# A change to a kernel

A Trainium2 kernel in raw Bass. Each change is traced through the code before it is run; then its result is given, and at the end why.

## The inputs

From the reference program:

~~~python
D_MODEL = 2048
BATCH = 1
SEQ = 512
DEPTH = 2
N_MIXERS = 2
ROPE_THETA = 500000.0
NORM_EPS = 1e-6
BLOCK = 128
POS_OFFSET_MAX = 1024
NEG_INF = -1e30
MLA_HEADS = 16
MLA_Q_RANK = 512
MLA_KV_RANK = 512
MLA_NOPE = 128
MLA_ROPE = 64
MLA_V = 128
MLA_WIDTH = MLA_HEADS * MLA_V
MLA_IN = MLA_Q_RANK + MLA_KV_RANK + MLA_ROPE + MLA_WIDTH
SWA_Q_HEADS = 32
SWA_KV_HEADS = 4
SWA_GROUP = SWA_Q_HEADS // SWA_KV_HEADS
SWA_HEAD_DIM = 64
SWA_WINDOW = 128
SWA_ROPE_DIM = SWA_HEAD_DIM // 4
SWA_WIDTH = SWA_Q_HEADS * SWA_HEAD_DIM
SWA_KV_WIDTH = SWA_KV_HEADS * SWA_HEAD_DIM
SWA_IN = SWA_WIDTH + 2 * SWA_KV_WIDTH + SWA_WIDTH
N_MLA = (DEPTH + 1) // 2
N_SWA = DEPTH // 2
DEPTH_2 = 1
CHUNK = 64
D_MIX = D_MODEL
SB_WIDTH = D_MIX // 2
LRU_WIDTH = D_MIX - SB_WIDTH
SB_HEAD_DIM = 128
SB_HEADS = SB_WIDTH // SB_HEAD_DIM
LRU_BLOCKS = 8
LRU_BLOCK_DIM = LRU_WIDTH // LRU_BLOCKS
CONV_WIDTH = 4
LRU_C = 8.0
Q_BLOCK = 128
EPS = 1e-6
D_IN = 4 * SB_WIDTH + 2 * LRU_WIDTH
def setup_inputs(seed=0):
    out = dict(first_inputs(seed))
    for name, value in second_inputs(seed + 1).items():
        if name != "x":
            out[name + "_2"] = value
    return out
def setup_inputs(seed=0):
    import zlib
    import numpy as np
    out = dict(_drawn_inputs(seed))
    spreads = {}
    factors = {'layer_norm': 3.785,
     'mla_q_norm': 8.0,
     'mla_kv_norm': 7.579,
     'swa_sinks': 6.419,
     'norm_gain_2': 5.326,
     'q_norm_gain_2': 8.0,
     'k_norm_gain_2': 8.0,
     'conv_b_2': 9.647,
     'lru_b_a_2': 64.0,
     'lru_b_x_2': 64.0}
    for name, (base, spread) in spreads.items():
        noise = np.random.default_rng([zlib.crc32(name.encode()), seed]).standard_normal(out[name].shape)
        drawn = base * np.exp(spread * noise) if base else spread * noise
        out[name] = __import__('jax').numpy.asarray(drawn.astype(out[name].dtype))
    for name, factor in factors.items():
        out[name] = (out[name] * factor).astype(out[name].dtype)
    return out
~~~

## The kernel

This version passes the check below. Parts that the changes do not touch are left out, as marked.

~~~python
from contextlib import ExitStack
import numpy as np
import concourse.bass as bass
from concourse import mybir
from concourse.alu_op_type import AluOpType as ALU
F32 = mybir.dt.float32
F32R = mybir.dt.float32r
I32 = mybir.dt.int32
ACT = mybir.ActivationFunctionType
AX = mybir.AxisListType
P = 128
S = 512
# ... lines 13 to 40 left out
PHASES = {"load": (1, 0, 0), "in": (1, 1, 9), "mla": (H1 + 1, H1, 2), "out1": (KC // 2 - 1, KC // 2, 2),
# ... lines 42 to 62 left out
BEFORE = {1: ("mla", H1, 0), 2: ("swa", PAIRS, 1), 3: ("stick", H3, 5)}
# ... lines 64 to 66 left out
PLAIN_LAST = 2
# ... lines 68 to 171 left out
        self.eng, self.me, self.sems, self.steps = eng, me, sems, steps
# ... lines 173 to 190 left out
def first_pieces(phases):
    at, found = 0, []
    for name, (_, units, tiles) in PHASES.items():
        if name in phases:
            found.append(PIECES * at)
        at += units * tiles
    return found
FIRST_OUTPUT_PIECES = first_pieces(OUTPUTS)
class Tile:
    def __init__(self, phase, i, k=0, odd=None):
        at = 0
        for name, (_, units, tiles) in PHASES.items():
            if name == phase:
                break
            at += units * tiles
# ... lines 206 to 286 left out
def build(nc, x, positions, sinks, params, consts, w, out):
# ... lines 288 to 291 left out
    with ExitStack() as ctx:
# ... lines 293 to 332 left out
            q_stack_a = sb("q_stack_a", [P, S], F32R, scope)
            kn_hi, kn_lo = sb("kn_hi", [P, S], F32R, scope), sb("kn_lo", [P, S], F32R, scope)
            with ExitStack() as early:
                angle, early_b = sb("angle", [P, S], F32, early), sb("early_b", [P, S], F32, early)
            v_hi, v_lo = sb("v_hi", [P, NB, 2 * V1], F32R, scope), sb("v_lo", [P, NB, 2 * V1], F32R, scope)
            prob = sb("prob", [P, NB * (NB + 1) // 2 * P], F32, scope)
            pT_hi, pT_lo = sb("pT_hi", [P, PT_STEP * 3 + S], F32R, scope), sb("pT_lo", [P, PT_STEP * 3 + S], F32R, scope)
            gate, th = square[:, 0, :], root
            scaled_table, acc_q, acc_kv = prob[:, 0:S], acc, prob[:, S:2 * S]
            c_raw = y_out
            top, minus, total, inv = (sb(n, [P, NB], F32, scope) for n in ("top", "minus", "total", "inv"))
            q_scale, root_tok, rstd_tok = sb("q_scale", [P, NB], F32, scope), sb("root_tok", [P, 2 * NB], F32, scope), sb("rstd_tok", [P, 2 * NB], F32, scope)
            rope_sin = sb("rope_sin", [P, S], F32, scope)
            pos_i, pos_f = early_b[:, :].bitcast(I32), prob[:, 0:S]
            HALF = ROPE1 // 2
            q_cos, q_sin, qr, kn = square[:, 1, :], prob[:, 0:S], prob[:, S:2 * S], prob[:, 0:S]
            k_sum, k_low, kt_hi, kt_lo = angle, early_b[0:ROPE1, :], q_stack_a, qn_lo
        with ExitStack() as scope:
            s_con = sb("s_con", [P, NSCON], F32, scope)
            s_dup = sb("s_dup", [P, 4 * P], F32R, scope)
            s_k_hi, s_k_lo = sb("s_k_hi", [P, KV2, S], F32R, scope), sb("s_k_lo", [P, KV2, S], F32R, scope)
            s_v_hi, s_v_lo = sb("s_v_hi", [P, NB, KV2 * HD2], F32R, scope), sb("s_v_lo", [P, NB, KV2 * HD2], F32R, scope)
            pair = sb("pair", [P, NB, 2, HD2], F32R, scope)
            s_y_low, s_y_sum = sb("s_y_low", [P, 2, S], F32, scope), sb("s_y_sum", [P, S], F32, scope)
            pairk_hi, pairk_lo = sb("pairk_hi", [P, S], F32R, scope), sb("pairk_lo", [P, S], F32R, scope)
            s_sinks = sb("s_sinks", [P, 2, H2], F32, scope)
            s_q, s_q_a, s_q_b = sb("s_q", [P, S], F32, scope), sb("s_q_a", [P, S], F32R, scope), sb("s_q_b", [P, S], F32R, scope)
            s_prob = sb("s_prob", [P, 2, 2 * S], F32, scope)
            s_pT_hi, s_pT_lo = sb("s_pT_hi", [P, 2 * 7 * P], F32R, scope), sb("s_pT_lo", [P, 2 * 7 * P], F32R, scope)
            s_y = sb("s_y", [P, 2, S], F32, scope)
            s_minus, s_total, s_sinkexp, s_inv = (sb(n, [P, 2, NB], F32, scope) for n in (
                "s_minus", "s_total", "s_sinkexp", "s_inv"))
            s_q_scale, s_sink = sb("s_q_scale", [P, NB], F32, scope), sb("s_sink", [P, 2, 2], F32, scope)
            s_cos, s_sin = sb("s_cos", [P, S], F32, scope), sb("s_sin", [P, S], F32, scope)
            s_gate, s_spin, s_th = square[:, 0, :], square[:, 1, :], root
            s_pos_i, s_pos_f = rope_table[:, :].bitcast(I32), s_q
        with ExitStack() as scope:
            d_con = sb("d_con", [P, 2 * P], F32, scope)
            d_strict, d_strict01 = d_con[:, 0:P], d_con[:, P:2 * P]
            d_q, d_q_hi, d_q_lo = sb("d_q", [P, S], F32, scope), sb("d_q_hi", [P, S], F32R, scope), sb("d_q_lo", [P, S], F32R, scope)
            d_k, d_k_hi, d_k_lo = sb("d_k", [P, S], F32, scope), sb("d_k_hi", [P, S], F32R, scope), sb("d_k_lo", [P, S], F32R, scope)
            d_v, d_v_hi, d_v_lo = sb("d_v", [P, S], F32, scope), sb("d_v_hi", [P, S], F32R, scope), sb("d_v_lo", [P, S], F32R, scope)
            d_abs, d_log, d_prob = (sb(n, [P, NB * (NB + 1) // 2 * P], F32, scope) for n in ("d_abs", "d_log", "d_prob"))
            d_pT_hi, d_pT_lo = sb("d_pT_hi", [P, PT_STEP * 3 + S], F32R, scope), sb("d_pT_lo", [P, PT_STEP * 3 + S], F32R, scope)
            d_w_hi, d_w_lo = sb("d_w_hi", [P, 2, P], F32R, scope), sb("d_w_lo", [P, 2, P], F32R, scope)
            d_ones = sb("d_ones", [P, P], F32R, scope)
            with ExitStack() as late:
                y_lru = sb("y_lru", [P, H3 - 1, S], F32, late)
            d_xc_hi, d_xc_lo = sb("d_xc_hi", [P, S], F32R, scope), sb("d_xc_lo", [P, S], F32R, scope)
            d_x, d_xc = sb("d_x", [P, S + CONV - 1], F32, scope), sb("d_xc", [P, S], F32, scope)
            d_r, d_i, d_a = (sb(n, [P, S], F32, scope) for n in ("d_r", "d_i", "d_a"))
            d_silu_s, d_silu_l = sb("d_silu_s", [P, S], F32, scope), sb("d_silu_l", [P, S], F32, scope)
            d_gl, d_thl = sb("d_gl", [P, S], F32, scope), sb("d_thl", [P, S], F32, scope)
            d_y = sb("d_y", [P, 2, S], F32, scope)
            d_w = sb("d_w", [P, 2, P], F32, scope)
            d_rate, d_half_a, d_half_x, d_t, d_u, d_z, d_z2 = (
                sb(n, [P, H3], F32, scope) for n in ("d_rate", "d_half_a", "d_half_x", "d_t", "d_u", "d_z", "d_z2"))
            d_gq = sb("d_gq", [P, 1], F32, scope)
            d_gate, d_th, d_sq = square[:, 0, :], root, square[:, 1, :]
        pp = [ctx.enter_context(nc.psum_tensor(f"pp{i}", [P, S], F32)) for i in range(2)]
        ps = [ctx.enter_context(nc.psum_tensor(f"ps{i}", [P, S], F32)) for i in range(3)]
        pt = [ctx.enter_context(nc.psum_tensor(f"pt{i}", [P, S], F32)) for i in range(2)]
        po = ctx.enter_context(nc.psum_tensor("po", [P, S], F32))
        def sem(name):
            return ctx.enter_context(nc.semaphore(name))
        sems = {e: sem(f"{n}_steps") for e, n in zip(ENGINES, ("tensor", "scalar", "vector", "gpsimd", "scalar_side", "vector_side"))}
        s_raw = [sem(f"raw{i}") for i in range(RAW)]
        s_ukv = sem("raw_ukv")
        s_hi, s_lo, s_used = sem("pieces_hi"), sem("pieces_lo"), sem("pieces_used")
        s_lru, s_ylru, s_dcon, s_pos, s_scon, s_par, s_const, s_spill, s_ystore, s_xfirst, s_out = (
            sem(n) for n in ("lru_weights", "y_lru_stored", "d_const", "pos", "s_const", "params", "const", "x_spilled", "y_stored", "x_first", "out"))
        s_xload = [sem(f"x_loaded{n}") for n in range(2)]
        s_yhi, s_yhi_g, s_ylo_g, s_ylo_v = sem("y_hi"), sem("y_hi_gpsimd"), sem("y_lo_gpsimd"), sem("y_lo_vector")
        s_turned = [sem(f"gathered_half{half}") for half in range(2)]
        s_values = [sem(f"values_half{half}") for half in range(2)]
        s_first = [[sem(f"first{k}_{p}") for p in range(PIECES)] for k in range(2)]
        s_x = [sem(f"x{n}") for n in range(len(X_GROUPS))]
        s_yload = [sem(f"y_loaded{n}") for n in range(4)]
        s_block = {b: sem(f"block{b}") for b in ("11", "12", "21", "22")}
        s_wsum, s_whi, s_wlo, s_product = sem("weight_sums"), sem("weights_hi"), sem("weights_lo"), sem("products_done")
# ... lines 413 to 418 stand in the diff
        def sc(name):
            s = CONST[name]
            return s_con[:, s.start - NCON:s.stop - NCON]
        def g(name, n):
            return par[:, PARAM[name].start + n:PARAM[name].start + n + 1]
        last_y = y_whole[:, KC - 1, :]
        QR, KN, QN = range(3)
        VALUES = range(2)
        def up_piece_of(tile, kind):
            return kind + 1 if tile.odd else kind
        def up_parts(tile):
            r = raw[:, tile.slot, :]
            if tile.odd:
                return (r[:, 0:RC * NOPE].rearrange("p (c n) -> p c n", c=RC),
                        r[:, RC * NOPE:4 * RC * NOPE].rearrange("p (c n) -> p c n", c=RC))
            return (r[:, 0:2 * RC * P].rearrange("p (c n) -> p c n", c=RC),
                    r[:, 2 * RC * P:3 * RC * P].rearrange("p (c n) -> p c n", c=RC))
        def weight_dmas(tile):
            i, k = tile.i, tile.k
            dst = raw[:, tile.slot, :]
            if tile.phase == "mla" and k == 1:
                nq, nk = NOPE + ROPE1, NOPE + V1
                uq = w["mla_w_uq"].rearrange("(c p) n -> p c n", p=P)
                ukv = w["mla_w_ukv"].rearrange("(c p) n -> p c n", p=P)
                first, second = up_parts(tile)
                if tile.odd:
                    return [(second[:, :, nk:nk + V1], ukv[:, :, bass.ds((i - 1) * nk + NOPE, V1)], s_ukv),
                            (first, uq[:, :, bass.ds(i * nq, NOPE)], s_raw[tile.slot]),
                            (second[:, :, 0:nk], ukv[:, :, bass.ds(i * nk, nk)], s_ukv)]
                return [(first[:, :, 0:nq], uq[:, :, bass.ds(i * nq, nq)], s_raw[tile.slot]),
                        (first[:, :, nq:nq + ROPE1], uq[:, :, bass.ds((i + 1) * nq + NOPE, ROPE1)], s_ukv),
                        (second, ukv[:, :, bass.ds(i * nk, NOPE)], s_ukv)]
            name, col = {
                "in": ("mla_w_in", min(k * P, C_KROPE - P // 2)),
                "mla": ("mla_w_in", C_GATE1 + i * P),
                "out1": ("mla_w_out", (i * 2 + k) * P),
                "kv": ("swa_w_in", C_K2 + k * P),
                "swa": ("swa_w_in", (i * P if k == 0 else C_GATE2 + i * P)),
                "out2": ("swa_w_out", (i * 2 + k) * P),
                "stick": ("w_in_2", (STICK_TILES[k % 6] * H3 + i) * P),
                "out3": ("w_out_2", (i * 2 + k) * P),
            }[tile.phase]
            return [(dst.rearrange("p (c n) -> p c n", c=KC),
                     w[name].rearrange("(c p) n -> p c n", p=P)[:, :, bass.ds(col, P)], s_raw[tile.slot])]
        def load_piece(eng, tile, p):
            piece = slice(p * PIECE, (p + 1) * PIECE)
            eng.dma_start(raw[:, tile.slot, piece], w["mla_w_in_first"][tile.k, :, piece]).then_inc(s_first[tile.k][p], 16)
        def load_tile(eng, tile):
            if tile.has(RAW):
                eng.wait_ge(s_lo, tile.raw_free())
            for dst, src, s in weight_dmas(tile):
                eng.dma_start(dst, src).then_inc(s, 16)
        def raw_piece(tile, p):
            r = raw[:, tile.slot, :]
            if tile.phase == "mla" and tile.k == 1:
                first, second = up_parts(tile)
                if tile.odd and p in VALUES:
                    return second[:, 2 * p:2 * p + 2, NOPE:NOPE + 2 * V1]
                if tile.odd:
                    return [second[:, :, 0:NOPE], first][p - len(VALUES)]
                return [first[:, :, NOPE:2 * NOPE], second, first[:, :, 0:NOPE]][p]
            if tile.phase == "out3":
                p = (p + PIECES // 2) % PIECES
            chunks = r[:, p * PIECE:(p + 1) * PIECE].rearrange("p (c n) -> p c n", n=P)
            return chunks[:, :, ROPE1:P] if stacked(tile, p) else chunks
        def split(buf, tile, p):
            n = 2 * V1 if tile.phase == "mla" and tile.k == 1 and tile.odd and p in VALUES else P
            return buf[:, tile.piece_slot(p), :].rearrange("p (c n) -> p c n", n=n)
        def hi(q, tile, p):
            if tile.at < 2:
                q.eng.wait_ge(s_first[tile.at][p], 16)
            elif p == 0:
                q.eng.wait_ge(s_raw[tile.slot], tile.loaded())
                if tile.phase == "mla" and tile.k == 1:
                    q.eng.wait_ge(s_ukv, lin(32, 32, tile.i))
            if tile.has(SPLIT // PIECES):
                q.eng.wait_ge(s_used, tile.slot_free(p))
            dst = split(w_hi, tile, p)
            if stacked(tile, p):
                dst = dst[:, :, 0:ROPE1]
# ... lines 499 to 516 left out
        def multiply(q, tile, p, psum, a_hi, a_lo, chunk, start, stop, before=lambda chunk: None,
                     chunks=range(PIECE // P), counted=1):
# ... lines 519 to 529 left out
        def multiply_tile(q, tile, psum, before=lambda chunk: None):
# ... lines 531 to 543 left out
        def loop(eng, a, b, step=1):
# ... lines 545 to 600 left out
        def load_y(q, n, part):
            attention, units, last = BEFORE[n]
            stores = sum(BEFORE[m][1] - 1 for m in range(1, n)) + (4 * part + 4 if n < 3 and part < 3 else units - 1)
            q.eng.wait_ge(s_ystore, 16 + 16 * stores)
            q.eng.wait_ge(s_used, Tile(attention, units - 1, last).used(part))
            chunks = slice(4 * part, min(4 * part + 4, KC - 1))
            q.eng.dma_start(y_whole[:, chunks, :], y_dram[chunks].rearrange("c p s -> p c s")).then_inc(s_yload[part], 16)
        def attention_dmas(q, phase, n):
            units, tiles = PHASES[phase][1:]
# ... lines 610 to 626 left out
            if phase == "mla":
                with loop(q.eng, 2, units - 1, 2) as i:
                    unit(i, True, False)
                    unit(i + 1, True, True)
            else:
                unit(2, False)
                with loop(q.eng, 3, units) as i:
                    unit(i, True)
            load_tile(q.eng, Tile(f"out{n}", 0, 0))
            if phase == "mla":
                gather(units - 1)
            load_tile(q.eng, Tile(f"out{n}", 0, 1))
            if phase == "swa":
                store_y(q, phase, units - 1, units - 3, "V.y_prev")
            for part in range(3):
                load_y(q, n, part)
            store_y(q, phase, units - 1, units - 2)
            if n == 1:
                q.eng.wait_ge(*q.at("V.qn_lo", body=units - 1, phase=phase))
                q.eng.dma_start(s_pos_i, positions.to_broadcast([P, S])).then_inc(s_pos, 16)
                q.eng.wait_ge(*q.at("T.s0", body=units, phase=phase))
                q.eng.dma_start(s_sinks[:, 0, :], sinks.to_broadcast([P, H2])).then_inc(s_pos, 16)
        def stick_dmas(q):
            units = PHASES["stick"][1]
            def lru_weights(i):
                if not (isinstance(i, int) and i == 0):
                    q.eng.wait_ge(*q.at("V.w_lo", body=i - 1, phase="stick"))
                for n, name in enumerate(("lru_w_a_2", "lru_w_x_2")):
                    q.eng.dma_start(d_w[:, n, :], w[name][bass.ds(i, 1)].rearrange("o i j -> (o i) j")).then_inc(s_lru, 16)
            def store(i, attention, lru):
                if attention:
                    q.eng.wait_ge(*q.at("V.y", body=i, phase="stick"))
                    q.eng.dma_start(y_dram[i - 1 + H3], d_y[:, 0, :]).then_inc(s_ystore, 16)
                if lru:
                    q.eng.wait_ge(*q.at("V.y_lru", body=i, phase="stick"))
                    q.eng.dma_start(y_dram[i], d_y[:, 1, :]).then_inc(s_ylru, 16)
            def unit(i, attention, lru):
                first = isinstance(i, int) and i == 0
                if not first:
                    for k in range(2):
                        load_tile(q.eng, Tile("stick", i, k))
                lru_weights(i)
                if not first:
                    store(i - 1, attention, lru)
                for k in range(2, 6):
                    if k == 3 and not first:
                        q.eng.wait_ge(*q.at("V.v_turned", body=i - 1, phase="stick"))
                        gather_dmas(q, P, range(QUADS), s_values)
                    if k == 5 and not first:
                        q.eng.wait_ge(*q.at("V.turned", body=i, phase="stick"))
                        gather_dmas(q, SLOTS, SYNC_BANDS)
                    load_tile(q.eng, Tile("stick", i, k))
            unit(0, False, False)
            unit(1, False, True)
            with loop(q.eng, 2, units) as i:
                unit(i, True, True)
            load_tile(q.eng, Tile("out3", 0, 0))
            q.eng.wait_ge(*q.at("V.y_lru", body=units - 1, phase="stick"))
            q.eng.wait_ge(s_ylru, 16 * (H3 - 1))
            q.eng.dma_start(y_lru[:, 0:H3 - 1, :], y_dram[0:H3 - 1].rearrange("c p s -> p c s")).then_inc(s_yload[0], 16)
            store(units - 1, True, False)
            load_tile(q.eng, Tile("out3", 0, 1))
            load_y(q, 3, 2)
        def output_dmas(q, n, after):
            phase = f"out{n}"
            load_tile(q.eng, Tile(phase, 1, 0))
            load_y(q, n, 3)
            load_tile(q.eng, Tile(phase, 1, 1))
            q.eng.wait_ge(*q.at("V.y", phase=BEFORE[n][0], body=BEFORE[n][1]))
            if n > 1:
                q.eng.wait_ge(s_spill, 16 * 4 * (n - 1))
            def old_x(a, b):
                return x_chunks(a, b) if n == 1 else x_dram[a:b].rearrange("c p s -> p c s")
            q.eng.dma_start(xT[:, 0:2, :], old_x(0, 2)).then_inc(s_xfirst, 16)
            units = PHASES[phase][1]
            if n == LAYERS:
                strassen_dmas(q, old_x)
                return
            q.eng.dma_start(xT[:, 2:KC // 2, :], old_x(2, KC // 2)).then_inc(s_xload[0], 16)
            def unit(i):
                for k in range(2):
                    load_tile(q.eng, Tile(phase, i, k))
                if isinstance(i, int) and i == 2:
                    q.eng.dma_start(xT[:, KC // 2:KC, :], old_x(KC // 2, KC)).then_inc(s_xload[1], 16)
            unit(2)
            unit(3)
            with loop(q.eng, 4, units) as i:
                unit(i)
            if n < LAYERS:
                for k in range(2):
                    load_tile(q.eng, Tile(after, 0, k))
        def store_out(q, i, k):
            if i < PLAIN_LAST:
# ... lines 720 to 726 stand in the diff
                k, rows = int(b[0]) - 1, (1 - (int(b[1]) - 1)) * HALF_K
                src = w["w_out_2"].rearrange("(c p) n -> p c n", p=P)[:, rows:rows + HALF_K, (2 * i + k) * P:(2 * i + k + 1) * P]
                q.eng.dma_start(raw_block(b).rearrange("p (c n) -> p c n", n=P), src).then_inc(s_block[b], 16)
            q.eng.dma_start(xT[:, HALF_K:KC - 1, :], y_dram[HALF_K:KC - 1].rearrange("c p s -> p c s")).then_inc(s_ycopy, 16)
            q.eng.wait_ge(s_lo, Tile("out3", PLAIN_LAST - 1, 1).count(PIECES - 1))
            for b in ("11", "12", "21", "22"):
                block(PLAIN_LAST, b)
            q.eng.dma_start(xT[:, 2:KC // 2, :], old_x(2, KC // 2)).then_inc(s_xload[0], 16)
            store_out(q, 0, 0)
            store_out(q, 0, 1)
            for i in range(PLAIN_LAST, units):
                first = i == PLAIN_LAST
                if i + 1 < units:
                    if first:
                        q.eng.wait_ge(s_wlo, split_of(i, "s4"))
                        block(i + 1, "12")
                    q.eng.wait_ge(s_wsum, wsum_of(i, "s2"))
                    q.eng.wait_ge(s_wsum, wsum_of(i, "s3"))
                    block(i + 1, "11")
                    q.eng.wait_ge(s_wlo, split_of(i, "s3"))
                    block(i + 1, "21")
                    if not first:
                        q.eng.wait_ge(s_wlo, split_of(i, "s4"))
                        block(i + 1, "12")
                    q.eng.wait_ge(s_wlo, split_of(i, "22"))
                    block(i + 1, "22")
                if first:
                    q.eng.wait_ge(s_tlo, 4)
                    q.eng.dma_start(xT[:, HALF_K:KC, :], old_x(HALF_K, KC)).then_inc(s_xload[1], 16)
                    store_out(q, 1, 0)
                    store_out(q, 1, 1)
                if i + 1 < units:
                    store_out(q, i, 0)
                    store_out(q, i, 1)
            for product, k, half in (("12", 0, 0), ("s3", 1, 1), ("s4", 0, 1), ("22", 1, 0)):
# ... lines 762 to 769 stand in the diff
            load_x(q.eng, 0)
            load_x(q.eng, 1)
            def x_hi(chunks):
                for j in chunks:
                    x_arrived(q, j)
                    copy_hi(q, act_hi[:, j, :], xT[:, j, :], f"hi{j}", g("g1", j))
            q.eng.wait_ge(*q.at("G.zero"))
            q.eng.activation(square[:, 1, 0:1], acc[:, 0:1], ACT.Copy)
            q.eng.wait_ge(s_par, 16)
            x_hi((0,))
            for part in range(4):
                hi(q, Tile("in", 0, 0), part)
                x_hi(range(4 * part if part else 1, 4 * part + 4))
                hi(q, Tile("in", 0, 1), part)
            for n in range(2 * PIECES):
                hi(q, Tile("in", 0, 2 + n // PIECES), n % PIECES)
                squared(q, 2 * n)
                squared(q, 2 * n + 1)
        def squared(q, j):
            q.eng.wait_ge(*q.at(f"V.lo{j}"))
            q.eng.activation(xT[:, j, :], xT[:, j, :], ACT.Square).then_inc(*q.did(f"sq{j}"))
        def load_V(q):
            q.body("load", 0)
            def x_lo(chunks):
                for j in chunks:
                    q.eng.wait_ge(*q.at(f"A.hi{j}"))
                    q.eng.scalar_tensor_tensor(act_lo[:, j, :], xT[:, j, :], g("g1", j), act_hi[:, j, :].bitcast(F32),
                                               ALU.mult, ALU.subtract).then_inc(*q.did(f"lo{j}"))
            q.eng.memset(kn_hi[:, :].bitcast(F32), 0.0).then_inc(*q.did("zeros"))
            x_lo((0,))
            for part in range(4):
                lo(q, Tile("in", 0, 0), part)
                x_lo(range(4 * part if part else 1, 4 * part + 4))
                lo(q, Tile("in", 0, 1), part)
            for n in range(2 * PIECES):
                lo(q, Tile("in", 0, 2 + n // PIECES), n % PIECES)
                if n == 1:
                    q.eng.wait_ge(s_const, 32)
                    q.eng.tensor_copy(pos_f, pos_i).then_inc(*q.did("pos"))
                if n:
                    sum_V(q, 2 * n - 2)
                    sum_V(q, 2 * n - 1)
            sum_V(q, KC - 2)
            sum_V(q, KC - 1)
        def sum_V(q, j):
            if j == 0:
                return
            q.eng.wait_ge(*q.at(f"A.sq{j}"))
            if j > 1:
                q.eng.wait_ge(*q.at(f"V.sum{j - 1}"))
            q.eng.tensor_tensor(acc[:, :], xT[:, 0, :] if j == 1 else acc[:, :], xT[:, j, :],
                                ALU.add).then_inc(*q.did(f"sum{j}"))
        def angles_V(q, psum, freq, cos_arg, sin_arg, tmp):
            for n, arg in enumerate((cos_arg, sin_arg)):
                angle_V(q, n, psum, freq, arg, tmp, c("turns2", n), c("phase2", n))
        def angle_V(q, n, psum, freq, arg, tmp, turns, phase):
            two_pi = 2 * np.pi
            c1 = 6.28125
            c2 = float(np.float32(np.round((two_pi - c1) * 2 ** 20) / 2 ** 20))
            c3 = two_pi - c1 - c2
            magic = 1.5 * 2 ** 23
            q.eng.tensor_scalar(arg, psum, freq, 1 / two_pi, ALU.mult, ALU.mult).then_inc(*q.did(f"a{n}0"))
            q.eng.wait_ge(*q.at(f"{q.me}.a{n}0"))
            q.eng.tensor_scalar(tmp, arg, turns, magic, ALU.add, ALU.add).then_inc(*q.did(f"a{n}1"))
            q.eng.wait_ge(*q.at(f"{q.me}.a{n}1"))
            q.eng.tensor_scalar(tmp, tmp, -magic, None, ALU.add).then_inc(*q.did(f"a{n}2"))
            q.eng.wait_ge(*q.at(f"{q.me}.a{n}2"))
            q.eng.tensor_scalar(arg, psum, freq, None, ALU.mult).then_inc(*q.did(f"a{n}3"))
            q.eng.wait_ge(*q.at(f"{q.me}.a{n}3"))
            q.eng.scalar_tensor_tensor(arg, tmp, -c1, arg, ALU.mult, ALU.add).then_inc(*q.did(f"a{n}4"))
            q.eng.wait_ge(*q.at(f"{q.me}.a{n}4"))
            q.eng.scalar_tensor_tensor(arg, tmp, -c2, arg, ALU.mult, ALU.add).then_inc(*q.did(f"a{n}5"))
            q.eng.wait_ge(*q.at(f"{q.me}.a{n}5"))
            q.eng.scalar_tensor_tensor(arg, tmp, -c3, arg, ALU.mult, ALU.add).then_inc(*q.did(f"a{n}6"))
            q.eng.wait_ge(*q.at(f"{q.me}.a{n}6"))
            q.eng.tensor_scalar(arg, arg, phase, 3.14159250, ALU.add, ALU.min).then_inc(*q.did(f"a{n}7"))
            q.eng.wait_ge(*q.at(f"{q.me}.a{n}7"))
            q.eng.tensor_scalar(arg, arg, -3.14159250, None, ALU.max).then_inc(*q.did(f"r{n}"))
            q.eng.wait_ge(*q.at(f"{q.me}.r{n}"))
        def load_G(q):
# ... lines 850 to 1316 left out
        def pipelined(q, body, phase, after, lookahead=True):
            units = PHASES[phase][1]
            if not lookahead:
                body(q, 0, True, False)
                body(q, 1, True, True)
                with loop(q.eng, 2, units - 1) as i:
                    body(q, i, True, True)
                body(q, units - 1, True, True)
                body(q, units, False, True)
# ... lines 1326 to 1328 left out
            with loop(q.eng, 2, units - 1) as i:
                body(q, i, True, True, Tile(phase, i + 1, 0))
            body(q, units - 1, True, True, after)
            body(q, units, False, True, None)
# ... lines 1333 to 1347 left out
        def y_hi(q, n, chunks):
            for j in chunks:
                if j == KC - 1:
                    attention, units, _ = BEFORE[n]
                    q.eng.wait_ge(*q.at("V.y", phase=attention, body=units))
# ... lines 1353 to 1389 left out
        def by_turns(q, phase, i, before, a=0):
# ... lines 1391 to 1398 left out
        def products_of(i):
            return FIRST_PRODUCTS if i == PLAIN_LAST else PRODUCTS
        def split_of(i, product):
            return len(PRODUCTS) * (i - PLAIN_LAST) + products_of(i).index(product) + 1
        def wsum_of(i, s):
            return len(SUMS) * (i - PLAIN_LAST) + (FIRST_SUMS if i == PLAIN_LAST else SUMS).index(s) + 1
        def new_of(i, product):
            return 4 * (i - PLAIN_LAST) + [p for p in products_of(i) if p in ("12", "s3", "s4", "22")].index(product) + 1
# ... lines 1407 to 1421 left out
        def strassen_T(q):
            for i in range(PLAIN_LAST, KC // 2):
                n, first = i - PLAIN_LAST, i == PLAIN_LAST
# ... lines 1425 to 1455 left out
        def y_sum_hi(q, t):
# ... lines 1457 to 1459 left out
            if t == 4:
                q.eng.wait_ge(s_used, Tile("out3", PLAIN_LAST - 1, 1).used(1))
# ... lines 1462 to 1480 left out
            q.eng.tensor_tensor(again, act_hi[:, KC - 1, :].bitcast(F32), act_lo[:, KC - 1, :].bitcast(F32), ALU.add).then_inc(s_ycopy, 1)
            q.eng.wait_ge(s_ycopy, 17)
            q.eng.tensor_tensor(after[:, 0:last, :], after[:, 0:last, :], y_lru[:, :, late], ALU.subtract)
            q.eng.tensor_tensor(after[:, last, :], after[:, last, :], d_y[:, 1, late], ALU.subtract).then_inc(s_tsum, 1)
            y_sum_lo(q, 1)
            q.eng.wait_ge(s_tlo, 1)
            q.eng.wait_ge(s_tsum, 2)
            q.eng.tensor_tensor(chain[:, 0:last, :], after[:, 0:last, :], y_lru[:, :, early], ALU.add)
            q.eng.tensor_tensor(chain[:, last, :], after[:, last, :], d_y[:, 1, early], ALU.add).then_inc(s_tsum, 1)
            q.eng.wait_ge(s_tsum, 3)
            q.eng.tensor_tensor(before, before, chain, ALU.subtract).then_inc(s_tsum, 1)
        def split_hi(q, i, product):
            g = split_of(i, product) - 1
            if g < len(RING):
                q.eng.wait_ge(s_used, Tile("out3", PLAIN_LAST - 1, 1).used(g))
            else:
                q.eng.wait_ge(s_product, g - len(RING) + 1)
            n = i - PLAIN_LAST
            if product[0] == "s":
                q.eng.wait_ge(s_wsum, wsum_of(i, product))
            else:
                q.eng.wait_ge(s_block[product], 16 * (n + 1))
            q.eng.activation(ring_of(i, product, w_hi), weights_of(product), ACT.Copy).then_inc(s_whi, 1)
        def weight_sums(q, i, *wanted):
            n = i - PLAIN_LAST
            for s in wanted:
                if s == "s1":
                    q.eng.wait_ge(s_block["21"], 16 * (n + 1))
                    q.eng.wait_ge(s_block["22"], 16 * (n + 1))
                    if n:
                        q.eng.wait_ge(s_wlo, split_of(i - 1, "s2"))
                    m = q.eng.tensor_tensor(w_sum, raw_block("21"), raw_block("22"), ALU.add)
                if s == "s3":
                    q.eng.wait_ge(s_block["11"], 16 * (n + 1))
                    q.eng.wait_ge(s_wsum, wsum_of(i, "s1"))
                    m = q.eng.tensor_tensor(raw_block("21"), raw_block("11"), raw_block("21"), ALU.subtract)
                if s == "s2":
                    q.eng.wait_ge(s_wlo, split_of(i, "s1"))
                    m = q.eng.tensor_tensor(w_sum, w_sum, raw_block("11"), ALU.subtract)
                if s == "s4":
                    q.eng.wait_ge(s_wlo, split_of(i, "12"))
                    q.eng.wait_ge(s_wsum, wsum_of(i, "s2"))
                    m = q.eng.tensor_tensor(raw_block("12"), raw_block("12"), w_sum, ALU.subtract)
                m.then_inc(s_wsum, 1)
        def split_lo(q, i, product):
            q.eng.wait_ge(s_whi, split_of(i, product))
            q.eng.tensor_tensor(ring_of(i, product, w_lo), weights_of(product), ring_of(i, product, w_hi).bitcast(F32),
                                ALU.subtract).then_inc(s_wlo, 1)
        def strassen_A(q):
            y_sum_hi(q, 1)
            y_sum_hi(q, 3)
            split_hi(q, PLAIN_LAST, "11")
            y_sum_hi(q, 2)
            split_hi(q, PLAIN_LAST, "12")
            y_sum_hi(q, 4)
            split_hi(q, PLAIN_LAST, "s1")
            split_hi(q, PLAIN_LAST, "s4")
            multiplied(q, Tile("out3", 1, 0))
            q.eng.activation(x_new(1, 0), output_bank(1, 0)[:, :], ACT.Copy).then_inc(s_unit1, 1)
            for i in range(PLAIN_LAST, KC // 2):
                n = i - PLAIN_LAST
                q.eng.wait_ge(s_product, split_of(i, "11"))
                if n:
                    q.eng.wait_ge(s_oldsum, 4 * (n - 1) + 1)
                    q.eng.wait_ge(s_sums, 3 * (n - 1) + 1)
                q.eng.activation(p1_sum, product_bank("11"), ACT.Copy).then_inc(s_part, 1)
                for product in products_of(i)[4:]:
                    split_hi(q, i, product)
                if i + 1 < KC // 2:
                    for product in PRODUCTS[0:4]:
                        split_hi(q, i + 1, product)
        def strassen_V(q):
            def scale_old(i):
                if i == HALF_K // 2:
                    q.eng.wait_ge(s_xload[1], 16 * LAYERS)
                for k in range(2):
                    old = xT[:, 2 * i + k, :]
                    m = q.eng.scalar_tensor_tensor(old, old, g("gf", 2 * i + k), rstd_f[:, :], ALU.mult, ALU.mult)
                m.then_inc(s_old, 1)
            def new(i, product, k, cols, sums):
# ... lines 1561 to 1567 stand in the diff
                n, first, more = i - PLAIN_LAST, i == PLAIN_LAST, i + 1 < KC // 2
                if first:
                    split_lo(q, i, "s2")
                    weight_sums(q, i, "s3")
                    y_sum_lo(q, 3)
                split_lo(q, i, "s3")
                if first:
                    y_sum_lo(q, 4)
                    split_lo(q, i, "22")
                    q.body("out3", 1)
                    q.eng.wait_ge(s_xload[0], 16 * LAYERS)
                    x_V(q, LAYERS, 1, 0)
                    x_V(q, LAYERS, 1, 1)
                    scale_old(i)
                new(i, "12", 0, early, 1)
                if not first:
                    split_lo(q, i, "s4")
                    split_lo(q, i, "22")
                q.eng.wait_ge(s_product, split_of(i, "s2"))
                q.eng.wait_ge(s_part, n + 1)
                if n:
                    q.eng.wait_ge(s_oldsum, 4 * n)
                q.eng.tensor_tensor(q_sum, product_bank("s2"), p1_sum, ALU.add).then_inc(s_sums, 1)
                q.eng.wait_ge(s_sums, 3 * n + 1)
                q.eng.tensor_tensor(u_sum, product_bank("s1"), q_sum, ALU.add).then_inc(s_sums, 1)
                if more:
                    scale_old(i + 1)
                    split_lo(q, i + 1, "11")
                if first:
                    new(i, "s4", 0, late, 2)
                new(i, "s3", 1, late, 3 if first else 2)
                q.eng.tensor_tensor(q_sum, product_bank("s3"), q_sum, ALU.add).then_inc(s_sums, 1)
                if more:
                    weight_sums(q, i + 1, "s1")
                    split_lo(q, i + 1, "12")
                if not first:
                    new(i, "s4", 0, late, 3)
                if more:
                    weight_sums(q, i + 1, "s3")
                    split_lo(q, i + 1, "s1")
                    weight_sums(q, i + 1, "s2")
                new(i, "22", 1, early, 4)
                if more:
                    weight_sums(q, i + 1, "s4")
                    split_lo(q, i + 1, "s2")
        def strassen_G(q):
            def add(i, k, cols, part):
                old = xT[:, 2 * i + k, cols]
                q.eng.tensor_tensor(old, old, part, ALU.add).then_inc(s_oldsum, 1)
            early, late = slice(0, HALF_S), slice(HALF_S, S)
            for i in range(PLAIN_LAST, KC // 2):
                n = i - PLAIN_LAST
                q.eng.wait_ge(s_part, n + 1)
                q.eng.wait_ge(s_old, n + 1)
                add(i, 0, early, p1_sum)
                q.eng.wait_ge(s_sums, 3 * n + 2)
                for k in (0, 1) if i == PLAIN_LAST else (1, 0):
                    add(i, k, late, u_sum)
                q.eng.wait_ge(s_sums, 3 * n + 3)
                add(i, 1, early, q_sum)
        def output_T(q, n):
            phase = f"out{n}"
            def unit(i, a=0):
                q.body(phase, i)
                by_turns(q, phase, i, lambda k: q.eng.wait_ge(*q.at(f"V.x{k}", i - 1)), a)
            q.body(phase, 0)
            if n == LAYERS:
                multiply(q, Tile(phase, 1, 0), 0, output_bank(1, 0), act_hi, act_lo, 0, True, False, counted=0)
                early_output(q, n, EARLY, 2 * PIECES, range(3, PIECE // P), 2)
                unit(1, 1)
            else:
                early_output(q, n, EARLY, 2 * PIECES)
                unit(1)
            if n == LAYERS:
                strassen_T(q)
                return
            with loop(q.eng, 2, PHASES[phase][0]) as i:
                unit(i)
        def x_new(i, k):
            return (acc, root)[k][:, :] if i == 1 else square[:, k, :]
        def output_A(q, n):
            phase, units = f"out{n}", PHASES[f"out{n}"][1]
# ... lines 1650 to 1680 left out
        def output_V(q, n):
# ... lines 1682 to 1702 left out
            if n == LAYERS:
                y_sums_V(q)
                split_lo(q, PLAIN_LAST, "11")
                split_lo(q, PLAIN_LAST, "12")
                weight_sums(q, PLAIN_LAST, "s1")
                split_lo(q, PLAIN_LAST, "s1")
                weight_sums(q, PLAIN_LAST, "s2", "s4")
                split_lo(q, PLAIN_LAST, "s4")
# ... lines 1711 to 1718 left out
        def x_V(q, n, i, k):
# ... lines 1720 to 1726 left out
            dst, src = x_new(i, k) if n == LAYERS else old, output_bank(i, k)[:, :]
# ... lines 1728 to 2895 left out
~~~

## The check

Each version is built for the chip and then run in the instruction-level simulator with its race detector on. The run must end, and the outputs must be finite and agree with the reference within bounds. A version can fail by a data race, a semaphore race, a deadlock, NaN or inf, wrong values, a read of memory that it has not written, or a refusal by the build. The simulator fills memory that was never written with NaN and refuses most reads of bytes that still belong to an earlier tile.

## Change 1, to the kernel above

~~~diff
--- before.py
+++ after.py
@@ -413,6 +413,7 @@
         s_tsum, s_thi, s_tlo, s_ycopy = sem("y_sums"), sem("y_sums_hi"), sem("y_sums_lo"), sem("y_again")
         s_part, s_old, s_oldsum, s_new = sem("parts_copied"), sem("old_scaled"), sem("old_summed"), sem("new_x")
         s_out2, s_sums, s_unit1 = sem("out_second"), sem("parts_summed"), sem("unit1_copied")
+        s_out_unit1 = sem("out_unit1")
         def c(name, n=None):
             s = CONST[name]
             return con[:, s] if n is None else con[:, s.start + n:s.start + n + 1]
@@ -720,7 +721,7 @@
                 q.eng.wait_ge(*q.at(f"V.x{k}", i, "out3"))
             else:
                 q.eng.wait_ge(s_new, new_of(i, ("s4", "22")[k]))
-            q.eng.dma_start(out[(i * 2 + k) * P:(i * 2 + k + 1) * P, :], x_new(i, k)).then_inc((s_out, s_out2)[k], 16)
+            q.eng.dma_start(out[(i * 2 + k) * P:(i * 2 + k + 1) * P, :], x_new(i, k)).then_inc(s_out_unit1 if i == 1 else (s_out, s_out2)[k], 16)
         def strassen_dmas(q, old_x):
             units = KC // 2
             def block(i, b):
@@ -762,8 +763,9 @@
                 i, cols = units - 1, slice(half * HALF_S, (half + 1) * HALF_S)
                 q.eng.wait_ge(s_new, new_of(i, product))
                 q.eng.dma_start(out[(2 * i + k) * P:(2 * i + k + 1) * P, cols], x_new(i, k)[:, cols]).then_inc((s_out, s_out2)[k], 16)
-            q.eng.wait_ge(s_out, 16 * (units + 1))
-            q.eng.wait_ge(s_out2, 16 * (units + 1))
+            q.eng.wait_ge(s_out_unit1, 32)
+            q.eng.wait_ge(s_out, 16 * units)
+            q.eng.wait_ge(s_out2, 16 * units)
             q.eng.wait_ge(s_spill, 16 * 4 * (LAYERS - 1))
         def load_A(q):
             q.body("load", 0)
@@ -1561,7 +1563,7 @@
                 n = i - PLAIN_LAST
                 q.eng.wait_ge(s_product, split_of(i, product))
                 q.eng.wait_ge(s_oldsum, 4 * n + sums)
-                q.eng.wait_ge((s_out, s_out2)[k], 16 * i)
+                q.eng.wait_ge((s_out, s_out2)[k], 16 * (i - 1))
                 q.eng.tensor_tensor(x_new(i, k)[:, cols], product_bank(product), xT[:, 2 * i + k, cols], ALU.add).then_inc(s_new, 1)
             early, late = slice(0, HALF_S), slice(HALF_S, S)
             for i in range(PLAIN_LAST, KC // 2):
~~~

### Trace

1. The diff by hunk.
   - Semaphores: `s_out_unit1 = sem("out_unit1")` is added.
   - `store_out`: both unit-1 stores now increment `s_out_unit1`. Other units keep `s_out` for k=0 and `s_out2` for k=1.
   - End of `strassen_dmas`: a wait of 32 on `s_out_unit1` is added, and the two final waits drop from 16*(units+1) to 16*units.
   - `new`: the wait before writing `x_new(i, k)` drops from 16*i to 16*(i-1).
   - No buffer, bank, shape or address changes.

2. Final counts. D_MODEL is 2048, so KC is 16 and `units = KC // 2` is 8. Before, `s_out` received units 0 to 6 (7 stores) and two half stores of unit 7: 9 * 16 = 144 = 16*(8+1). After, unit 1 is gone: 128 = 16*8. `s_out2` has the same sum, since unit 7 uses k=0 for "12" and "s4", and k=1 for "s3" and "22". The new semaphore receives 16 twice, and 32 is its full total. All three final waits are reachable and demand every increment.

3. First trip of `new`, i=2, k=0. Which memory does it overwrite? `x_new` gives `(acc, root)[k]` only for i == 1, else `square[:, k, :]`. So unit 2 overwrites unit 0's output. The wait is now `s_out >= 16`. Could another store supply that 16? Unit 1 no longer increments it, and `store_out(q, 2, 0)` first waits for `s_new` at `new_of(2, "s4")`, which Vector raises after this wait. Only the full completion of store (0,0) meets it. The Trainium skill's DMA page says that only the full 16 shows that the data landed, and warns about two DMAs in flight sharing a semaphore. Here there is one.

4. Same trip, k=1. "s3" is the first k=1 write, with `s_out2 >= 16`. Only store (0,1) can have incremented it; store (2,1) waits for product "22", which comes later in Vector's order. `square[:, 1, :]` is safe.

5. Middle trip, i=4. The wait is 48: units 0, 2 and 3, i.e. three stores. Unit 3 is the one reading `square` last. Unit 4's store cannot be issued before unit 4's `new`, so 48 cannot be reached with unit 3 incomplete.

6. Last trip, i=7. The wait is 96: units 0, 2, 3, 4, 5, 6. The first half store of unit 7 is issued after `new(7,"12",...)` and may raise `s_out` while Vector later repeats the wait for "s4". Could this stand in for unit 6? Vector has already passed 96 at "12", when no half store existed, so unit 6 was complete. The k=1 pair, "s3" then "22", behaves the same.

7. Two DMAs on `s_out_unit1`. Stores (1,0) and (1,1) may be in flight together. Nothing printed waits for 16 of it; the sole wait is 32, which needs both sets of increments. Their order does not matter.

8. What ordering was lost? Formerly `new(2,"12",0,...)` also implied that store (1,0) had finished reading `acc`, and the k=1 wait implied it for `root`. Does a later instruction write either? Printed Vector writes after it go to `q_sum`, `u_sum`, `w_sum`, the split rings, raw blocks, `xT` and `square`. `p1_sum` in unit 2 is written by Scalar with no store wait even before the change. The definitions of `q_sum` and `u_sum` are left out. Vector writes `q_sum` just after the relaxed k=0 wait, so an alias with `acc` would now be exposed. No printed line makes one. `u_sum` precedes the first k=1 wait, so that old wait never protected a `root` alias for it.

9. Can the queue stall? `store_out(q, 1, 0)` waits on `V.x0`, body 1, after `s_tlo` 4 and the `xT` load. Vector reaches `x_V(q, LAYERS, 1, 0)` before any `new`. Every changed wait asks for no later event than before, so no cycle is added.

10. Legality and space. One more semaphore uses no SBUF or PSUM. The architecture page gives 256 per NeuronCore; the printed list is a few dozen plus small arrays, far below that. The name is unique among those printed.

11. Weighing. The riskiest new access is Vector's write of `square` at unit 2 under the lower threshold; `store_out` sending unit 1 elsewhere, together with the `x_new` selection, closes it. The residual doubt is an unseen alias of `acc` with a temporary. Counts are exact at first, middle and last trips, so the forecast is a pass.

Verdict before the run: it passes the check (chance of passing: 84 in 100).

### Result

The version passed the check.

## Why change 1 passed

A near version failed with a semaphore race:

~~~text
SemaphoreRace: DVE (I-11922) waits for semaphore $122 out >= 16, which can be met by SP (I-687) (incremented it to 16) and also by SP (I-702) (incremented it to 32): on hardware the wait may pass after either.
~~~

From that version to this one:

~~~diff
--- before.py
+++ after.py
@@ -414,4 +414,5 @@
         s_part, s_old, s_oldsum, s_new = sem("parts_copied"), sem("old_scaled"), sem("old_summed"), sem("new_x")
         s_out2, s_sums, s_unit1 = sem("out_second"), sem("parts_summed"), sem("unit1_copied")
+        s_out_unit1 = sem("out_unit1")
         def c(name, n=None):
             s = CONST[name]
@@ -721,5 +722,5 @@
             else:
                 q.eng.wait_ge(s_new, new_of(i, ("s4", "22")[k]))
-            q.eng.dma_start(out[(i * 2 + k) * P:(i * 2 + k + 1) * P, :], x_new(i, k)).then_inc((s_out, s_out2)[k], 16)
+            q.eng.dma_start(out[(i * 2 + k) * P:(i * 2 + k + 1) * P, :], x_new(i, k)).then_inc(s_out_unit1 if i == 1 else (s_out, s_out2)[k], 16)
         def strassen_dmas(q, old_x):
             units = KC // 2
@@ -763,6 +764,7 @@
                 q.eng.wait_ge(s_new, new_of(i, product))
                 q.eng.dma_start(out[(2 * i + k) * P:(2 * i + k + 1) * P, cols], x_new(i, k)[:, cols]).then_inc((s_out, s_out2)[k], 16)
-            q.eng.wait_ge(s_out, 16 * (units + 1))
-            q.eng.wait_ge(s_out2, 16 * (units + 1))
+            q.eng.wait_ge(s_out_unit1, 32)
+            q.eng.wait_ge(s_out, 16 * units)
+            q.eng.wait_ge(s_out2, 16 * units)
             q.eng.wait_ge(s_spill, 16 * 4 * (LAYERS - 1))
         def load_A(q):
@@ -1562,5 +1564,5 @@
                 q.eng.wait_ge(s_product, split_of(i, product))
                 q.eng.wait_ge(s_oldsum, 4 * n + sums)
-                q.eng.wait_ge((s_out, s_out2)[k], 16 if i == PLAIN_LAST else 16 * i)
+                q.eng.wait_ge((s_out, s_out2)[k], 16 * (i - 1))
                 q.eng.tensor_tensor(x_new(i, k)[:, cols], product_bank(product), xT[:, 2 * i + k, cols], ALU.add).then_inc(s_new, 1)
             early, late = slice(0, HALF_S), slice(HALF_S, S)
~~~

The easiest place to break is the first `new` of unit 2, which overwrites `square[:, k, :]`, the buffer that unit 0's store reads. Its wait is now `16 * (i - 1)` = 16. That is sound only if no store but unit 0's can bring the semaphore to 16 before the wait passes. The line that secures this is `.then_inc(s_out_unit1 if i == 1 else (s_out, s_out2)[k], 16)`: unit 1's stores read `acc` and `root` and no longer count on `s_out` or `s_out2`. Unit 2's own store waits for `s_new`, raised after this wait.

The near version also waited for 16 at `PLAIN_LAST`, but kept unit 1's stores on the same semaphores. Its message reports a DVE wait for `out >= 16` that SP I-687 or SP I-702 can meet. These are likely store (0,0) and store (1,0); the message does not name them. With two DMAs in flight on one semaphore, early increments of the later one can fill the count, so 16 did not show that `square` had been read. The rule comes from the message and from the Trainium skill's DMA page, which asks for one semaphore per in-flight slot.

Later units want 16*(i-1): unit 7 wants 96, six stores (0, 2 to 6). The final totals are 32, 128 and 128.

The trace in hindsight. The forecast was right. Step 3 decided it: unit 1 no longer increments `s_out`, and store (2,0) cannot precede the wait. The recounts hold: 144 before and 128 after, 16 at unit 2, 48 at unit 4 from units 0, 2 and 3, 96 at unit 7 from six stores, and 32 on the new semaphore. Step 6 rightly sees that the k=0 wait of 96 first passes before any half store of unit 7 exists. Step 8 rested on left-out definitions of `q_sum` and `u_sum`; the pass settles for the simulator that no alias with `acc` or `root` was exposed by the weaker wait, and nothing about the chip. Step 10's semaphore total was an estimate, and the build accepted it.

To carry over. When a wait on a shared DMA completion semaphore is lowered to cover fewer stores, check that every store still in flight that the wait does not need increments another semaphore, or that its increment is ordered after the wait or after the increments that the wait counts, then recount the later thresholds and the final totals.
